# A change to a kernel

A Trainium2 kernel in Tile. Each change is traced through the code before it is run; then its result is given, and at the end why.

## The inputs

From the reference program:

~~~python
D_MODEL = 2048
BATCH = 1
SEQ = 256
DEPTH = 1
MOBA_HEADS = 8
MOBA_HEAD_DIM = 128
MOBA_WIDTH = MOBA_HEADS * MOBA_HEAD_DIM
MOBA_BLOCK = 256
MOBA_TOPK = 3
MOBA_Q_CHUNK = 64
PARTIAL_ROPE_DIM = MOBA_HEAD_DIM // 4
MLA_HEADS = 8
MLA_NOPE_DIM = 128
MLA_ROPE_DIM = 64
MLA_V_DIM = 128
MLA_Q_RANK = 512
MLA_KV_RANK = 256
MLA_WIDTH = MLA_HEADS * MLA_V_DIM
MLA_Q_BLOCK = 128
ROPE_THETA = 500000.0
D_FF = -(-8 * D_MODEL // (3 * 256)) * 256
EPS = 1e-6
N_BRANCHES = 2
IN_SIZES = (MOBA_WIDTH, MOBA_WIDTH, MOBA_WIDTH, MLA_Q_RANK, MLA_KV_RANK, MLA_ROPE_DIM, N_BRANCHES * D_MODEL)
IN_COLS = sum(IN_SIZES)
kernel_name = "hybrid_moba_mla_gated_block"
_drawn_inputs = setup_inputs
def setup_inputs(seed: int = 0) -> dict:
    key = jax.random.key(seed)
    ks = jax.random.split(key, 17)
    def dense(k, shape, fan_in):
        return jax.random.normal(k, shape, jnp.float32) * (fan_in ** -0.5)
    def gain(k, shape):
        return 1.0 + 0.02 * jax.random.normal(k, shape, jnp.float32)
    L = DEPTH
    return {
        "x": jax.random.normal(ks[0], (BATCH, SEQ, D_MODEL), jnp.float32),
        "positions": jnp.broadcast_to(jnp.arange(SEQ, dtype=jnp.int32), (BATCH, SEQ)),
        "attn_norm": gain(ks[1], (L, D_MODEL)),
        "w_in": dense(ks[2], (L, D_MODEL, IN_COLS), D_MODEL),
        "q_norm": gain(ks[3], (L, MLA_Q_RANK)),
        "w_uq": dense(ks[4], (L, MLA_Q_RANK, MLA_HEADS * (MLA_NOPE_DIM + MLA_ROPE_DIM)), MLA_Q_RANK),
        "kv_norm": gain(ks[5], (L, MLA_KV_RANK)),
        "w_ukv": dense(ks[6], (L, MLA_KV_RANK, MLA_HEADS * (MLA_NOPE_DIM + MLA_V_DIM)), MLA_KV_RANK),
        "w_branch_a": dense(ks[7], (L, MOBA_WIDTH, D_MODEL), MOBA_WIDTH),
        "w_branch_b": dense(ks[8], (L, MLA_WIDTH, D_MODEL), MLA_WIDTH),
        "w_out": dense(ks[9], (L, D_MODEL, D_MODEL), D_MODEL),
        "ffn_norm": gain(ks[10], (L, D_MODEL)),
        "w_gate": dense(ks[11], (L, D_MODEL, D_FF), D_MODEL),
        "w_up": dense(ks[12], (L, D_MODEL, D_FF), D_MODEL),
        "w_down": dense(ks[13], (L, D_FF, D_MODEL), D_FF),
        "final_norm": gain(ks[14], (D_MODEL,)),
    }
def setup_inputs(seed=0):
    import zlib
    import numpy as np
    out = dict(_drawn_inputs(seed))
    spreads = {}
    factors = {'attn_norm': 8.0, 'q_norm': 8.0, 'kv_norm': 8.0, 'ffn_norm': 3.927, 'final_norm': 2.786}
    for name, (base, spread) in spreads.items():
        noise = np.random.default_rng([zlib.crc32(name.encode()), seed]).standard_normal(out[name].shape)
        drawn = base * np.exp(spread * noise) if base else spread * noise
        out[name] = __import__('jax').numpy.asarray(drawn.astype(out[name].dtype))
    for name, factor in factors.items():
        out[name] = (out[name] * factor).astype(out[name].dtype)
    return out
~~~

## The kernel

This version passes the check below. Parts that the changes do not touch are left out, as marked.

~~~python
import math
from contextlib import ExitStack
import numpy as np
import concourse.bass as bass
import concourse.tile as tile
from concourse import mybir
from concourse._compat import with_exitstack
from concourse.masks import make_identity
F32 = mybir.dt.float32
F32R = mybir.dt.float32r
I32 = mybir.dt.int32
AF = mybir.ActivationFunctionType
OP = mybir.AluOpType
P = 128
NT = 2
S = NT * P
D = 2048
DFF = 5632
HEADS = 8
QR, KVR, ROPE = 512, 256, 64
THETA = 500000.0
EPS = 1e-6
BIG = -3.0e38
SC_A = 128 ** -0.5
SC_B = 192 ** -0.5
CQ0 = 3 * 1024
CKV0 = CQ0 + QR
GA0 = CKV0 + KVR + ROPE
GB0 = GA0 + D
RAWS = 4
AHEAD = 3
START = 8
TAIL = 4
TSLOTS = 33
RAWS2 = 2
SEVEN_FIRST = "1 5 2 3 6 4 7 a20 a22 a30 a32 b20 b22 b30 b32"
BETWEEN = "1 a20 5 2 a22 3 6 a30 4 7 a32 b20 b22 b30 b32"
DOWN = "a20 a22 a30 a32 1 5 a40 2 3 a42 6 4 7 b20 b22 b30 b32 b40 b42"
def _inv2pi_parts():
    from fractions import Fraction
    digits = "0.15915494309189533576888376337251436203445964574045644874766734405889679763422653509"
    r = Fraction(digits)
    parts = []
    for _ in range(5):
        e = math.floor(math.log2(float(abs(r))))
        q = Fraction(2) ** (e - 10)
        c = q * (r // q)
        parts.append(float(c))
        r -= c
    return parts
@with_exitstack
def block_kernel(ctx: ExitStack, tc, x, positions, attn_norm, w_in, q_norm, w_uq, kv_norm, w_ukv,
                 w_branch_a, w_branch_b, w_out, ffn_norm, w_gate, w_up, w_down, final_norm,
                 inv_freq, out):
    nc = tc.nc
    ctx.enter_context(tc.manual_schedule())
    consts = ctx.enter_context(tc.tile_pool(name="consts", bufs=1))
    rawp = ctx.enter_context(tc.tile_pool(name="raw", bufs=RAWS))
    splitp = ctx.enter_context(tc.tile_pool(name="split", bufs=AHEAD + 1))
    tpool = ctx.enter_context(tc.tile_pool(name="big", bufs=TSLOTS))
    attn_ctx = ctx.enter_context(ExitStack())
    work = attn_ctx.enter_context(tc.tile_pool(name="work", bufs=2))
    psum = ctx.enter_context(tc.tile_pool(name="psum", bufs=4, space=bass.MemoryType.PSUM))
    def const(shape, name, dt=F32):
        return consts.tile(shape, dt, name=name)
    def acon(shape, name, dt=F32):
        return work.tile(shape, dt, name=name, tag=name, bufs=1)
    def big(shape, name, dt=F32):
        assert int(np.prod(shape[1:])) == 1024
        return tpool.tile(shape, dt, name=name, tag="T")
    def tps(shape, name, tag="tp"):
        return psum.tile(shape, F32, name=name, tag=tag)
# ... lines 73 to 77 left out
    def load_x(c0, n, eng):
        eng.dma_start(xt[c0 // 512][:, :, c0 % 512:c0 % 512 + n],
                      x[:, c0:c0 + n].rearrange("(t p) n -> p t n", p=P))
# ... lines 81 to 87 left out
    invf = const([P, 32], "invf")
    gcol = {"attn": 0, "q": 0, "kv": 4, "ffn": 6}
    def load_gain(key, g):
        n = g.shape[0] // P
        nc.sync.dma_start(grow[key != "attn"][gcol[key]:gcol[key] + n, :], g.rearrange("(k p) -> k p", p=P))
# ... lines 93 to 100 left out
    def gains(i):
        g = gT[i] = const([P, P], f"gT{i}")
        gps = tps([P, P], f"gps{i}")
        nc.tensor.transpose(gps, grow[i], ident)
        nc.vector.tensor_copy(g, gps)
    def gain(key, k):
        return gT[key != "attn"][:, gcol[key] + k: gcol[key] + k + 1]
    L = {}
    def rstd(ss, n, name, apart=False):
        v, r, t = [const([P, NT], name + x) for x in ("_v", "", "_t")]
        def root():
            nc.vector.tensor_reduce(out=v, in_=ss, axis=mybir.AxisListType.X, op=OP.add)
            nc.vector.tensor_scalar(v, v, 1.0 / n, EPS, op0=OP.mult, op1=OP.add)
            if apart:
                later(1, lambda: nc.scalar.activation(t, v, AF.Sqrt))
            else:
                nc.scalar.activation(t, v, AF.Sqrt)
        def invert():
            nc.vector.reciprocal(r, t)
            nc.vector.tensor_mul(t, r, r)
            nc.vector.tensor_mul(t, t, v)
            nc.vector.tensor_scalar(t, t, -0.5, 1.5, op0=OP.mult, op1=OP.add)
            nc.vector.tensor_mul(r, r, t)
        L[name[5:] + "_v"] = v
        return r, root, invert
    junk = const([P, 512], "junk", mybir.dt.bfloat16)
    def sumsq(src, acc):
        nc.scalar.activation(junk[:, :src.shape[-1]], src, AF.Square, accum_out=acc)
    def split_out(src, hi, lo, scale=None):
        if scale is None:
            nc.scalar.copy(hi, src)
            nc.vector.tensor_sub(lo, src, f32(hi))
        else:
            nc.scalar.mul(hi, src, scale)
            nc.vector.scalar_tensor_tensor(lo, src, scale, f32(hi), op0=OP.mult, op1=OP.subtract)
    def transpose4(nat, hi, lo, name, key=None, k0=0, nk=4, j0=0, first=False):
        for j in range(j0, nk, 2):
            tp = tps([P, 2, S], f"{name}_tp{j}")
            for k in range(2):
                for t in range(NT):
                    nc.tensor.transpose(tp[:, k, t * P:(t + 1) * P],
                                        nat[:, t, (j + k) * P:(j + k + 1) * P], ident)
            if key is None:
                split_out(tp, hi[:, j:j + 2, :], lo[:, j:j + 2, :])
            else:
                gk = [gain(key, k0 + j + k) for k in range(2)]
                for k in range(2):
                    if first:
                        nc.vector.tensor_scalar(hi[:, j + k, :], tp[:, k, :], gk[k], None, op0=OP.mult)
                    else:
                        nc.scalar.mul(hi[:, j + k, :], tp[:, k, :], gk[k])
                for k in range(2):
                    nc.vector.scalar_tensor_tensor(lo[:, j + k, :], tp[:, k, :], gk[k], f32(hi[:, j + k, :]),
                                                   op0=OP.mult, op1=OP.subtract)
    def spread(d, nat, hi, lo, name, key=None, k0=0):
        for i in range(2):
            later(d + i, lambda i=i: transpose4(nat, hi, lo, name, key, k0, 2 * i + 2, 2 * i))
    def turned(nat, F, name, j, key=None, k0=0, tag="tp"):
        tp = tps([P, 2, S], f"{name}_tp{j}", tag)
        for k in range(2):
            for t in range(NT):
                nc.tensor.transpose(tp[:, k, t * P:(t + 1) * P], nat[:, t, (j + k) * P:(j + k + 1) * P], ident)
        if key is None:
            nc.scalar.copy(F[:, j:j + 2, :], tp)
        else:
            for k in range(2):
                nc.scalar.mul(F[:, j + k, :], tp[:, k, :], gain(key, k0 + j + k))
    def cut(F, name):
        hi, lo = [big([P, 4, S], name + x, F32R) for x in "hl"]
        nc.scalar.copy(hi, F)
        nc.vector.tensor_sub(lo, F, f32(hi))
        return hi, lo
    def row_sums(F0, F1, name):
        q = [big([P, 2, 4, P], f"{name}q{i}") for i in range(2)]
        o = [[big([P, 2, 4, P], f"{name}q{i}{x}", F32R) for x in "hl"] for i in range(2)]
        a11, a12, a21, a22 = F0[:, :, 0:P], F1[:, :, 0:P], F0[:, :, P:S], F1[:, :, P:S]
        v = nc.vector
        def add():
            v.tensor_add(q[0][:, 0], a21, a22)
            v.tensor_sub(q[0][:, 1], q[0][:, 0], a11)
            v.tensor_sub(q[1][:, 0], a11, a21)
            v.tensor_sub(q[1][:, 1], a12, q[0][:, 1])
        def finish():
            for i in range(2):
                nc.scalar.copy(o[i][0], q[i])
                v.tensor_sub(o[i][1], q[i], f32(o[i][0]))
        return o, add, finish
    def rope(o1, o2, x1, x2, c, s, shape, name):
        ts = [work.tile(shape, F32, name=f"{name}_{i}", tag=f"rope{i}", bufs=1) for i in range(4)]
        nc.vector.tensor_mul(ts[0], x1, c)
        nc.vector.tensor_mul(ts[1], x2, s)
        nc.vector.tensor_mul(ts[2], x2, c)
        nc.vector.tensor_mul(ts[3], x1, s)
        nc.vector.tensor_sub(o1, ts[0], ts[1])
        nc.vector.tensor_add(o2, ts[2], ts[3])
    rt = {}
    def rope_tables():
# ... lines 198 to 214 left out
        def angles():
            v.tensor_copy(posf, posi)
            for t in range(NT):
                v.tensor_scalar(a[:, t, :], invf, posf[:, t:t + 1], None, op0=OP.mult)
            v.tensor_copy(ah, a)
            v.tensor_sub(al, a, ahf)
        def products():
            for i, (src, j) in enumerate([(ahf, 0), (ahf, 1), (ahf, 2), (al, 0), (al, 1)]):
                v.tensor_scalar(f[:, i], src, c[j], None, op0=OP.mult)
            v.tensor_copy(n_i, scr[:, 0:320])
            v.tensor_copy(n_f, n_i)
            v.tensor_sub(scr[:, 0:320], scr[:, 0:320], n_f)
        def sums():
            v.tensor_add(acc, fl[:, 2], fl[:, 4])
            for src, j in ((ahf, 3), (ahf, 4), (al, 2), (al, 3)):
                v.scalar_tensor_tensor(acc, src.rearrange("p t f -> p (t f)"), c[j], acc, op0=OP.mult, op1=OP.add)
            for i in (1, 3, 0):
                v.tensor_add(acc, acc, fl[:, i])
        def wrap():
            v.tensor_scalar(scr[:, 704:768], acc, 0.25, None, op0=OP.add)
            v.tensor_copy(ti, tf)
            v.tensor_copy(tn, ti)
            v.tensor_sub(tf, tf, tn)
        def fold():
            for op, back in ((OP.is_gt, OP.subtract), (OP.is_lt, OP.add)):
                v.tensor_scalar(tn, tf, 0.5 if op == OP.is_gt else -0.5, None, op0=op)
                v.tensor_tensor(tf, tf, tn, op=back)
            v.tensor_scalar(tf, tf, 0.49999997, -0.49999997, op0=OP.min, op1=OP.max)
        def sines():
            nc.scalar.activation(sc.rearrange("p a t f -> p (a t f)"), tf, AF.Sin, scale=2.0 * math.pi)
            for i in range(2):
                v.tensor_copy(sa[:, i], sc[:, i].rearrange("p t (f two) -> p t f two", two=2)[:, :, :, 0])
        return [angles, products, sums, wrap, fold, sines]
    jobs = []
    def job(w, kt, lhs, done, name):
        jobs.append(dict(w=w, kt=kt, n=w.shape[1], lhs=lhs, done=done, name=name))
    def pair(w, kt, ops, begin, name, order):
        jobs.append(dict(w=w, kt=kt, ops=ops, begin=begin, name=name, order=order))
    later_q = {}
    now = [0]
    def later(d, fn):
        later_q.setdefault(now[0] + d, []).append(fn)
    def lhs_of(tiles_hi, tiles_lo):
        return lambda kt, t: (tiles_hi[kt // 4][:, kt % 4, t * P:(t + 1) * P],
                              tiles_lo[kt // 4][:, kt % 4, t * P:(t + 1) * P])
    ssx = const([P, NT, 4], "ssx")
    xh = [big([P, 4, S], f"xh{c}", F32R) for c in range(4)]
    xl = [big([P, 4, S], f"xl{c}", F32R) for c in range(4)]
    R = {}
    def x_piece(i):
        c, j = divmod(i, 2)
        transpose4(xt[c], xh[c], xl[c], f"xT{c}", "attn", 4 * c, 2 * j + 2, 2 * j, first=i == 0)
    def x_squares(c):
        for t in range(NT):
            sumsq(xt[c][:, t, :], ssx[:, t, c:c + 1])
    xlhs = lhs_of(xh, xl)
    win = lambda c0, n: w_in[:, c0:c0 + n]
    def scaled(ps, nat, r, eng="v"):
        for t in range(NT):
            if eng == "v":
                nc.vector.tensor_scalar(nat[:, t], ps[t], r[:, t:t + 1], None, op0=OP.mult)
            else:
                nc.scalar.mul(nat[:, t], ps[t], r[:, t:t + 1])
    R["x"], x_root, x_invert = rstd(ssx, D, "rstd_x")
# ... lines 279 to 281 left out
    def cq_done(ps):
        nat = big([P, NT, 512], "cq")
        L["cqh"], L["cql"] = [big([P, 4, S], n, F32R) for n in ("cqh", "cql")]
        def leave():
            scaled(ps, nat, R["x"])
            for t in range(NT):
                sumsq(nat[:, t, :], ssq[:, t])
        later(3, leave)
        spread(6, nat, L["cqh"], L["cql"], "cqT", "q")
        later(6, q_root)
        later(8, q_invert)
# ... lines 293 to 302 left out
        def rotate():
            rope(krn[:, :, 0:32], krn[:, :, 32:64], a[:, :, 0:32], a[:, :, 32:64], rt["cos"], rt["sin"],
                 [P, NT, 32], "krope")
            for i in range(2):
                nc.scalar.copy(krs[:, :, 0, i, :], krn)
            for i in range(2):
                nc.vector.tensor_sub(krs[:, :, 1, i, :], krn, f32(krs[:, :, 0, 0, :]))
        def turn():
            tp = tps([P, 2, S], "kr_tp")
            for l in range(2):
                for t in range(NT):
                    nc.tensor.transpose(tp[:, l, t * P:(t + 1) * P],
                                        f32(krs[:, t, l]).rearrange("p i d -> p (i d)"), ident)
            nc.scalar.copy(kr, tp)
# ... lines 317 to 322 left out
    def gate_done(key, c):
        def done(ps):
            nat = gates[key, c] = big([P, NT, 512], f"g{key}{c}")
            scaled(ps, nat, R["x"])
        return done
    def sigmoid(key, c):
        g = gates[key, c]
        nc.scalar.activation(g, g, AF.Sigmoid)
    yT = {}
    PT = [acon([P, 2, 512], f"PT{i}", F32R) for i in range(2)]
    for p in PT:
        nc.gpsimd.memset(f32(p[:, :, 0:P]), 0.0)
    def attention(branch, h, passes, v_of, scale, d1=3, d2=2):
        st = {}
        def stage_s():
            ps = tps([P, NT, S], f"s{branch}{h}")
# ... lines 339 to 342 left out
            s = work.tile([P, 384], F32, name=f"sm{branch}{h}", tag="s")
            mx = work.tile([P, NT], F32, name=f"mx{branch}{h}", tag="mx")
            rs = work.tile([P, NT], F32, name=f"rs{branch}{h}", tag="rs")
            sl = (slice(0, P), slice(P, 384))
            nc.vector.tensor_add(s[:, sl[0]], ps[:, 0, :P], maskf[:, sl[0]])
            for t, src, add in ((0, ps[:, 0, P:], s[:, sl[0]]), (1, ps[:, 1, :], maskf[:, sl[1]])):
                nc.vector.tensor_tensor_reduce(out=s[:, sl[t]], in0=src, in1=add, scale=1.0,
                                               scalar=BIG, op0=OP.add, op1=OP.max, accum_out=mx[:, t:t + 1])
            nc.vector.tensor_scalar(mx, mx, -scale, None, op0=OP.mult)
            for t in range(NT):
                nc.scalar.activation(s[:, sl[t]], s[:, sl[t]], AF.Exp, bias=mx[:, t:t + 1], scale=scale,
                                     accum_out=rs[:, t:t + 1])
            nc.vector.reciprocal(rs, rs)
            for t in range(NT):
                nc.vector.tensor_scalar(s[:, sl[t]], s[:, sl[t]], rs[:, t:t + 1], None, op0=OP.mult)
            st["p"] = s
            later(d1, stage_t)
        def stage_t():
            s = st["p"]
            tp = tps([P, 384], f"pT{branch}{h}")
            for i, j in enumerate((2, 0, 1)):
                nc.tensor.transpose(tp[:, i * P:(i + 1) * P], s[:, j * P:(j + 1) * P], ident)
            pt = st["pt"] = PT[h % 2]
            split_out(tp, pt[:, 0, P:512], pt[:, 1, P:512])
            later(d2, stage_y)
        def stage_y():
            yp = tps([P, S], f"y{branch}{h}")
            pt = st["pt"]
            i = 0
            for kt in range(NT):
                vh, vl = v_of(kt)
                r = slice(256, 512) if kt == 0 else slice(0, 256)
                for l, q in ((vh, 0), (vl, 0), (vh, 1)):
                    nc.tensor.matmul(yp, lhsT=l, rhs=pt[:, q, r], start=i == 0, stop=i == 5)
                    i += 1
            yh, yl = yT[branch]
            split_out(yp, yh[h // 4][:, h % 4, :], yl[h // 4][:, h % 4, :])
        stage_s()
    def scores(t, lh, ll, k):
        if t == 0:
            return [(l, k[:, :, 0:P]) for l in (lh, ll)]
        return [(lh, k[:, 0]), (lh, k[:, 1]), (ll, k[:, 0])]
    def new_y(b):
        yT[b] = ([big([P, 4, S], f"y{b}h{i}", F32R) for i in range(2)],
                 [big([P, 4, S], f"y{b}l{i}", F32R) for i in range(2)])
    def uq_done(c):
        def done(ps):
# ... lines 390 to 393 left out
            qrn = work.tile([P, NT, 2, ROPE], F32, name=f"qrn{c}", tag="qrn", bufs=1)
            qrs = work.tile([P, NT * 2, 2, ROPE], F32R, name=f"qrs{c}", tag="qrs", bufs=1)
# ... lines 396 to 399 left out
            def rotate():
                for t in range(NT):
                    cs = rt["cos"][:, t, None, :].to_broadcast([P, 2, 32])
                    sn = rt["sin"][:, t, None, :].to_broadcast([P, 2, 32])
                    rope(qrn[:, t, :, 0:32], qrn[:, t, :, 32:64], hv[:, t, :, 128:160], hv[:, t, :, 160:192],
                         cs, sn, [P, 2, 32], f"qrope{c}{t}")
                flat = qrn.rearrange("p t h d -> p (t h) d")
                split_out(flat, qrs[:, :, 0], qrs[:, :, 1])
            def nope_T():
                tp = tps([P, 2, S], f"qn_tp{c}")
                for j in range(2):
                    for t in range(NT):
                        nc.tensor.transpose(tp[:, j, t * P:(t + 1) * P], nat[:, t, j * 192:j * 192 + P], ident)
                split_out(tp, qn[:, 0], qn[:, 1])
            def rope_T():
                tp = tps([P, 2, S], f"qr_tp{c}")
                for j in range(2):
                    for t in range(NT):
                        nc.tensor.transpose(tp[:, j, t * P:(t + 1) * P],
                                            f32(qrs[:, 2 * t + j]).rearrange("p l d -> p (l d)"), ident)
                nc.scalar.copy(qr, tp)
            later(2, nope_T)
            later(4, rotate)
            later(6, rope_T)
        return done
    def ukv_done(c):
        def done(ps):
            kn = work.tile([P, NT, 2, P], F32, name=f"kn{c}", tag="kn", bufs=1)
# ... lines 428 to 435 left out
            def go():
                tp = tps([P, 2, S], f"kn_tp{c}")
                for j in range(2):
                    for t in range(NT):
                        nc.tensor.transpose(tp[:, j, t * P:(t + 1) * P], kn[:, t, j, :], ident)
                split_out(tp, kT[:, 0], kT[:, 1])
# ... lines 442 to 444 left out
            for j in range(2):
                later(7 + 3 * j, lambda j=j: mla_head(c, j))
        return done
    def mla_head(c, j):
        qn, kn, qr, kr, v = L["qn", c], L["kn", c], L["qr", c // 2][:, c % 2], L["kr"], L["v", c]
        def passes(t):
            q = slice(t * P, (t + 1) * P)
            rope_part = [(qr[:, j, q], kr[:, :, 0:P])] if t == 0 else [(qr[:, j, q], kr[:, l]) for l in range(2)]
            return scores(t, qn[:, 0, j, q], qn[:, 1, j, q], kn[:, :, j]) + rope_part
        attention("b", 2 * c + j, passes,
                  lambda kt: (v[:, 0, kt, j * P:(j + 1) * P], v[:, 1, kt, j * P:(j + 1) * P]), SC_B)
    def qk_done(key, c):
        def done(ps):
# ... lines 458 to 460 left out
            def rotate(t):
                cs = rt["cos_a"][:, t, None, :].to_broadcast([P, 4, 16])
                sn = rt["sin_a"][:, t, None, :].to_broadcast([P, 4, 16])
                rope(hv[:, t, :, 0:16], hv[:, t, :, 16:32], hv[:, t, :, 0:16], hv[:, t, :, 16:32],
                     cs, sn, [P, 4, 16], f"{key}rope{c}{t}")
            if key == "q":
                T = L[key, c] = [big([P, 4, S], f"{key}T{l}{c}", F32R) for l in "hl"]
            else:
                T = L[key, c] = [big([P, 2, 2, S], f"{key}T{i}{c}", F32R) for i in range(2)]
            for t in range(NT):
                later(4 + t, lambda t=t: rotate(t))
            if key == "q":
                spread(7, nat, T[0], T[1], f"{key}T{c}")
            else:
                for i in range(2):
                    later(7 + i, lambda i=i: transpose4(nat[:, :, 256 * i:], T[i][:, 0], T[i][:, 1],
                                                        f"{key}T{c}{i}", nk=2))
        return done
    def v_done(c):
        def done(ps):
            hi, lo = L["va", c] = [big([P, NT, 512], f"va{l}{c}", F32R) for l in "hl"]
            for t in range(NT):
                split_out(ps[t], hi[:, t], lo[:, t], R["x"][:, t:t + 1])
            if c == 0:
                new_y("a")
            for j in range(4):
                later(2 + 4 * j, lambda j=j: moba_head(c, j))
        return done
    def moba_head(c, j):
        (qh, ql), kt, (vh, vl) = L["q", c], L["k", c], L["va", c]
        def passes(t):
            q = slice(t * P, (t + 1) * P)
            return scores(t, qh[:, j, q], ql[:, j, q], kt[j // 2][:, :, j % 2])
        attention("a", 4 * c + j, passes,
                  lambda kt: (vh[:, kt, j * P:(j + 1) * P], vl[:, kt, j * P:(j + 1) * P]), SC_A)
    def wb_done(c):
        def done(ps):
            g = gates["b", c]
            for t in range(NT):
                nc.vector.tensor_mul(g[:, t], ps[t], g[:, t])
        return done
    mF, mop = {}, {}
    hop, hF, aF, aop = {}, {}, {}, {}
    ssh = const([P, NT, 4], "ssh")
    ssf = const([P, NT, 4], "ssf")
    R["h"], h_root, h_invert = rstd(ssh, D, "rstd_h", True)
    R["h0"], h0_root, h0_invert = rstd(ssh[:, :, 0:1], 512, "rstd_h0", True)
    hs = const([P, NT], "hs")
    def wa_done(c):
        def done(ps):
            a, b = gates["a", c], gates["b", c]
            for t in range(NT):
                nc.vector.tensor_mul(a[:, t], ps[t], a[:, t])
            nc.vector.tensor_add(b, a, b)
            if c < 2:
                mF[c] = big([P, 4, S], f"mF{c}")
                for i in range(2):
                    later(2 + i, lambda i=i: turned(b, mF[c], f"mT{c}", 2 * i))
                def ready():
                    mop[c] = cut(mF[c], f"m{c}")
                    if c == 1:
                        mop["s"], add, finish = row_sums(mF[0], mF[1], "m")
                        later(1, add)
                        later(2, finish)
                later(4, ready)
            else:
                mop[c] = [big([P, 4, S], f"m{c}{x}", F32R) for x in "hl"]
                spread(2, b, *mop[c], f"mT{c}")
        return done
    def h_leaves(c, ps, keys):
        h = xt[c]
        for t in range(NT):
            nc.vector.tensor_add(h[:, t], ps[keys[t]], h[:, t])
            sumsq(h[:, t], ssh[:, t, c:c + 1])
        d = (6, 7, 1, 2)[c]
        if c == 0:
            later(2, h0_root)
            later(5, h0_invert)
        st = {}
        def rows():
            st["n"] = big([P, NT, 512], f"hr{c}")
            for t in range(NT):
                nc.scalar.mul(st["n"][:, t], h[:, t], R["h0"][:, t:t + 1])
            hF[c] = big([P, 4, S], f"hF{c}")
        def ready():
            hop[c] = cut(hF[c], f"h{c}")
            if c == 1:
                hop["s"], add, finish = row_sums(hF[0], hF[1], "h")
                later(1, add)
                later(2, finish)
        later(d, rows)
        for i in range(2):
            later(d + 2 + i, lambda i=i: turned(st["n"], hF[c], f"hT{c}", 2 * i, "ffn", 4 * c))
        later(d + 4, ready)
        if c == 3:
            later(1, h_root)
            later(4, h_invert)
            def both():
                nc.vector.tensor_mul(hs, L["h0_v"], R["h0"])
                nc.vector.tensor_mul(hs, hs, R["h"])
            later(5, both)
    def alone(jb, A, B):
        ps, pos = jb["accs"], jb["pos"]
        for u, dst, key in (("P1", A[:, 0], "22"), ("P5", B[:, 1], "12"), ("P6", B[:, 0], "22"), ("P7", A[:, 1], "22")):
            later(pos[u], lambda dst=dst, key=key: nc.scalar.copy(dst, ps[key]))
    def to_residual(jb, j, name):
        A, B = big([P, NT, 512], f"{name}A{j}"), big([P, NT, 512], f"{name}B{j}")
        alone(jb, A, B)
        for i, x in enumerate((A, B)):
            later(jb["pos"]["P7"] + 1 + i, lambda i=i, x=x: nc.vector.tensor_add(xt[2 * j + i], xt[2 * j + i], x))
    def wout_begin(j):
        def begin(jb):
            ps, pos = jb["accs"], jb["pos"]
            to_residual(jb, j, "wo")
            later(pos["a"] + 1, lambda: h_leaves(2 * j, ps, ("11", "21")))
            later(pos["b"], lambda: h_leaves(2 * j + 1, ps, ("12", "22")))
        return begin
    def gu_begin(c):
        def begin(jb):
            ps, pos = jb["accs"], jb["pos"]
            A, B = big([P, NT, 512], f"ga{c}"), big([P, NT, 512], f"up{c}")
            alone(jb, A, B)
            def gate():
                for t, k in enumerate(("11", "21")):
                    nc.vector.tensor_add(A[:, t], ps[k], A[:, t])
                    nc.scalar.activation(A[:, t], A[:, t], AF.Silu, scale=hs[:, t:t + 1])
                for t in range(NT):
                    nc.scalar.mul(A[:, t], A[:, t], hs[:, t:t + 1])
            def up():
                for t, k in enumerate(("12", "22")):
                    nc.vector.tensor_add(B[:, t], ps[k], B[:, t])
                    nc.vector.tensor_mul(A[:, t], A[:, t], B[:, t])
                aF[c] = big([P, 4, S], f"aF{c}")
            later(pos["a"] + 1, gate)
            later(pos["b"], up)
            for i in range(2):
                later(pos["b"] + 3 + i, lambda i=i: turned(A, aF[c], f"aT{c}", 2 * i))
        return begin
    def load_gfin():
        gf = L["gf"] = [big([P, 2, 512], f"gf{i}") for i in range(2)]
        for i in range(2):
            nc.sync.dma_start(gf[i].rearrange("p a b -> p (a b)"),
                              final_norm[i * 1024:(i + 1) * 1024].partition_broadcast(P))
    vf = const([P, NT], "vf")
    o_dram = out.rearrange("(t p) n -> p t n", p=P)
    def dn_begin(j):
        def begin(jb):
            ps, pos = jb["accs"], jb["pos"]
            to_residual(jb, j, "dn")
            def leave(i):
                h = xt[2 * j + i]
                for t in range(NT):
                    nc.vector.tensor_add(h[:, t], ps[("11", "21", "12", "22")[2 * i + t]], h[:, t])
                    sumsq(h[:, t], ssf[:, t, 2 * j + i:2 * j + i + 1])
                later(3, lambda: nc.vector.tensor_mul(h, h, L["gf"][j][:, i, None, :].to_broadcast([P, NT, 512])))
            if j == 0:
                later(pos["a"], lambda: leave(0))
                later(pos["b"], lambda: leave(1))
        return begin
    def begin_norm():
        nc.vector.tensor_reduce(out=vf, in_=ssf[:, :, 0:2], axis=mybir.AxisListType.X, op=OP.add)
        nc.vector.tensor_scalar(vf, vf, EPS * D, None, op0=OP.add)
        nc.scalar.activation(warm, warm, AF.Sqrt)
    def last_slab(t, ps):
        h, sq = xt[2][:, t], ssf[:, t, 2:3]
        nc.vector.tensor_add(h, ps, h)
        sumsq(h, sq)
        nc.vector.tensor_mul(h, h, L["gf"][1][:, 0])
        nc.vector.tensor_add(vf[:, t:t + 1], vf[:, t:t + 1], sq)
    def last_done(t, ps):
        h, g = xt[3], L["gf"][1][:, 1]
        v, r, u, ss = [const([P, n], f"{x}_f{t}") for x, n in (("v", 1), ("r", 1), ("u", 1), ("ss", 2))]
        for i in range(2):
            sl = slice(256 * i, 256 * i + 256)
            nc.vector.tensor_add(h[:, t, sl], ps[:, sl], h[:, t, sl])
            sumsq(h[:, t, sl], ss[:, i:i + 1])
        nc.vector.tensor_scalar(v, ss[:, 0:1], ss[:, 1:2], vf[:, t:t + 1], op0=OP.add, op1=OP.add)
        nc.scalar.activation(u, v, AF.Sqrt, scale=1.0 / D)
        nc.vector.reciprocal(r, u)
        nc.vector.scalar_tensor_tensor(u, r, v, r, op0=OP.mult, op1=OP.mult)
        nc.vector.tensor_scalar(u, u, -0.5 / D, 1.5, op0=OP.mult, op1=OP.add)
        nc.vector.tensor_mul(r, r, u)
        for c in (0, 1, 3, 2):
            hc = xt[c][:, t]
            if c == 0:
                nc.vector.tensor_scalar(hc, hc, r, None, op0=OP.mult)
            elif c == 3:
                nc.vector.scalar_tensor_tensor(hc, hc, r, g, op0=OP.mult, op1=OP.mult)
            else:
                nc.scalar.mul(hc, hc, r)
            nc.sync.dma_start(o_dram[:, t, c * 512:(c + 1) * 512], hc)
    job(win(CQ0, QR), 16, xlhs, cq_done, "cq")
    def gate_job(key, c):
        job(win((GA0 if key == "a" else GB0) + 512 * c, 512), 16, xlhs, gate_done(key, c), f"g{key}{c}")
    gate_job("b", 0)
    job(win(CKV0, KVR + ROPE), 16, xlhs, ckv_done, "ckv")
# ... lines 657 to 660 left out
    for c in range(4):
        job(w_uq[:, 384 * c:384 * (c + 1)], 4,
            lambda kt, t: (L["cqh"][:, kt, t * P:(t + 1) * P], L["cql"][:, kt, t * P:(t + 1) * P]),
            uq_done(c), f"uq{c}")
        job(w_ukv[:, 512 * c:512 * (c + 1)], 2,
            lambda kt, t: (L["ckv"][:, 0, kt, t * P:(t + 1) * P], L["ckv"][:, 1, kt, t * P:(t + 1) * P]),
            ukv_done(c), f"ukv{c}")
        fill[c]()
    job(win(2048, 512), 16, xlhs, v_done(0), "v0")
    ylhs = lambda b: (lambda kt, t: lhs_of(*yT[b])(kt, t))
    for c in range(4):
        job(w_branch_b[:, 512 * c:512 * (c + 1)], 8, ylhs("b"), wb_done(c), f"wb{c}")
    job(win(512, 512), 16, xlhs, qk_done("q", 1), "q1")
    job(win(1536, 512), 16, xlhs, qk_done("k", 1), "k1")
    job(win(2560, 512), 16, xlhs, v_done(1), "v1")
    for c in range(4):
        gate_job("a", c)
    for c in range(4):
        job(w_branch_a[:, 512 * c:512 * (c + 1)], 8, ylhs("a"), wa_done(c), f"wa{c}")
    slabs = lambda w, j: [w[:, 512 * c:512 * (c + 1)] for c in (2 * j, 2 * j + 1)]
    for j in range(2):
        pair(slabs(w_out, j), 16, mop, wout_begin(j), f"wo{j}", (SEVEN_FIRST, BETWEEN)[j])
    for c in range(11):
        pair((w_gate[:, 512 * c:512 * (c + 1)], w_up[:, 512 * c:512 * (c + 1)]), 16, hop, gu_begin(c), f"gu{c}",
             BETWEEN if c else SEVEN_FIRST)
    for j in range(2):
        pair(slabs(w_down, j), 44, aop, dn_begin(j), f"dn{j}", DOWN)
    groups, steps = [], []
    def add_group(w, k0, nk):
        groups.append((w, k0, nk))
        return len(groups) - 1
    def add_step(jb, g, off, mm, pre=None, tag=None):
        steps.append(dict(job=jb, g=g, off=off, mm=mm, src=len(steps), pre=pre,
                          read=off == 2 and tag in ("P1", "P5", "P6", "P7")))
        if tag is not None:
            jb.setdefault("pos", {})[tag] = len(steps) - jb["step0"]
    def normal_lhs(jb, k0, t):
        return lambda k: jb["lhs"](k0 + k, t)
    def block(ops, c, k0, t):
        return lambda k: [x[:, k0 + k, t * P:(t + 1) * P] for x in ops[c]]
    def row_sum(ops, i, k0):
        return lambda k: [x[:, i % 2, k0 + k] for x in ops["s"][i // 2]]
    def pair_steps(jb):
        ops, n = jb["ops"], jb["kt"] // 4
        order = jb["order"].split()
        done = max(int(u[1]) for u in order if u[0] in "ab") + 1
        G = {}
        def get(x, c):
            if (x, c) not in G:
                G[x, c] = add_group(jb["w"][x], 4 * c, 4)
        for u in order:
            for x, c in {"1": ((0, 0), (1, 0)), "5": ((0, 1), (1, 1))}.get(u, (("ab".find(u[0]), int(u[-2:-1] or 0)),)):
                if x >= 0:
                    get(x, c)
        for c in range(done, n):
            get(0, c)
            get(1, c)
        sub = lambda o, x, y: (lambda: nc.vector.tensor_sub(raws[G[o]], raws[G[x]], raws[G[y]]))
        def seven(name, key, src, lhs, pre=None):
            for k0 in (0, 2):
                add_step(jb, G[src], k0, [(key, lhs(k0))], pre if k0 == 0 else None, name)
        def eight(x, c, k0, tag=None):
            keys = ("11", "21") if x == 0 else ("12", "22")
            add_step(jb, G[x, c], k0, [(keys[t], block(ops, c, k0, t)) for t in range(NT)], None, tag)
        A = lambda c, t: (lambda k0: block(ops, c, k0, t))
        S_ = lambda i: (lambda k0: row_sum(ops, i - 1, k0))
        T1, T2 = sub((1, 0), (1, 0), (0, 0)), sub((1, 0), (1, 1), (1, 0))
        T3, T4 = sub((0, 0), (1, 0), (0, 0)), sub((0, 1), (0, 1), (1, 0))
        products = {"1": ("22", (0, 0), A(0, 0), T1), "5": ("12", (1, 0), S_(1)), "2": ("11", (0, 1), A(1, 0), T2),
                    "3": ("12", (1, 1), S_(4), T3), "6": ("22", (1, 0), S_(2), T4), "4": ("21", (0, 1), A(1, 1)),
                    "7": ("22", (0, 0), S_(3))}
        for u in order:
            if u in products:
                seven("P" + u, *products[u])
            else:
                eight("ab".index(u[0]), int(u[1]), int(u[2]), u[0])
        for c in range(done, n):
            for x, k0 in ((0, 0), (0, 2), (1, 0), (1, 2)) if c == n - 1 else ((0, 0), (1, 0), (0, 2), (1, 2)):
                eight(x, c, k0, "ab"[x])
    for jb in jobs:
        jb["step0"] = len(steps)
        if "begin" in jb:
            pair_steps(jb)
            continue
        k0 = 0
        while k0 < jb["kt"]:
            nk = min(2 if len(groups) < 2 else 4, jb["kt"] - k0)
            g = add_group(jb["w"], k0, nk)
            for k in range(k0, k0 + nk, 2):
                add_step(jb, g, k - k0, [(t, normal_lhs(jb, k, t)) for t in range(NT)])
            k0 += nk
    tail = steps[-TAIL:]
    steps[-TAIL:] = [dict(st, mm=st["mm"][t:t + 1]) for t in range(NT) for st in tail]
    step_of = {jb["name"]: jb["step0"] for jb in jobs}
    for s, st in enumerate(steps):
        jb = st["job"]
        for key, _ in st["mm"]:
            jb.setdefault("first", {}).setdefault(key, s)
            jb.setdefault("last", {})[key] = s
    def at(name, d, fn):
        later_q.setdefault(step_of[name] + d, []).append(fn)
    raws, splits, uses = {}, {}, {}
    for s, st in enumerate(steps):
        if st["src"] == s:
            uses[st["g"]] = uses.get(st["g"], 0) + 1
    n_loaded, home = [0], {}
    def load(pool=rawp):
        g = n_loaded[0]
        if g >= len(groups):
            return
        n_loaded[0] += 1
        w, k0, nk = groups[g]
        home[g] = pool
        t = pool.tile([P, 4, 512], F32, name=f"raw{g}", tag="raw")
        v = t[:, :nk, :w.shape[1]]
        nc.sync.dma_start(v, w[k0 * P:(k0 + nk) * P, :].rearrange("(k p) n -> p k n", p=P))
        raws[g] = v
    def split(s):
        if s >= len(steps) or steps[s]["src"] != s:
            return
        st = steps[s]
        g = st["g"]
        if st["pre"]:
            st["pre"]()
        v = raws[g][:, st["off"]:st["off"] + 2, :]
        n = v.shape[-1]
        hi = splitp.tile([P, 2, 512], F32R, name=f"wh{s}", tag="wh")[:, :, :n]
        lo = splitp.tile([P, 2, 512], F32R, name=f"wl{s}", tag="wl")[:, :, :n]
        nc.scalar.copy(hi, v)
        nc.vector.tensor_sub(lo, v, f32(hi))
        splits[s] = (hi, lo)
        uses[g] -= 1
        if uses[g] == 0:
            del raws[g]
            load(home[g])
# ... lines 796 to 805 left out
    nc.sync.dma_start(invf, inv_freq.partition_broadcast(P))
    for key, g in (("q", q_norm), ("kv", kv_norm), ("ffn", ffn_norm)):
        load_gain(key, g)
    gains(0)
    x_piece(0)
    ready = [0]
    def split_until(s):
        while ready[0] <= s:
            split(ready[0])
            ready[0] += 1
    split_until(1)
    for i in range(1, 8):
        at("cq", i - 1, lambda i=i: x_piece(i))
    at("cq", 7, lambda: gains(1))
    angles, products, sums, wrap, fold, sines = rope_tables()
    for name, i, fn in (("gb0", 1, angles), ("gb0", 3, products), ("gb0", 4, sums), ("gb1", 1, wrap),
                        ("gb1", 3, fold), ("gb1", 4, sines)):
        at(name, i, fn)
    for c in range(4):
        at("cq", 3 + c, lambda c=c: x_squares(c))
        at("wb0", c, lambda c=c: sigmoid("b", c))
        at("wa0", c, lambda c=c: sigmoid("a", c))
    at("cq", 8, x_root)
    at("cq", 9, x_invert)
    def close_attention():
        attn_ctx.close()
        more = ctx.enter_context(tc.tile_pool(name="raw2", bufs=RAWS2, reuse_waits="tile"))
        for _ in range(RAWS2):
            load(more)
    at("wa0", 0, close_attention)
    def feed(j, c):
        def go():
            aop[c] = cut(aF[c], f"d{j}_{c}")
        return go
    def feed_sums():
        aop["s"], add, finish = row_sums(aF[0], aF[1], "d")
        add()
        later(2, finish)
    for j in range(2):
        at(f"dn{j}", -4, feed(j, 2))
        at(f"dn{j}", -2, feed(j, 3))
        at(f"dn{j}", 6, feed(j, 4))
        for c in range(5, 11):
            at(f"dn{j}", 26 + 4 * (c - 5) - 4, feed(j, c))
    for i in range(2):
        at("dn0", i, feed(0, i))
    at("dn0", 2, feed_sums)
    at("dn0", 30, load_gfin)
    at("dn1", 40, begin_norm)
    for s, st in enumerate(steps):
        now[0] = s
        jb = st["job"]
        if s == jb["step0"]:
            jb["accs"] = {}
            if "begin" in jb:
                jb["begin"](jb)
        if s >= START:
            split_until(s + AHEAD)
        while later_q.get(s):
            later_q[s].pop(0)()
        later_q.pop(s, None)
        if s < START:
            split_until(s + 2)
        hi, lo = splits[st["src"]]
        n = hi.shape[-1]
        accs = jb["accs"]
        for key, _ in st["mm"]:
            if jb["first"][key] == s:
                accs[key] = psum.tile([P, 512], F32, name=f"acc{s}_{key}", tag="acc")[:, :n]
        for i in range(2):
            for k in range(2):
                for key, lhs in st["mm"]:
                    nc.tensor.matmul(accs[key], lhsT=lhs(k)[i], rhs=hi[:, k],
                                     start=i == 0 and k == 0 and jb["first"][key] == s, stop=False,
                                     skip_group_check="begin" in jb)
        for key, lhs in st["mm"]:
            for k in range(2):
                nc.tensor.matmul(accs[key], lhsT=lhs(k)[0], rhs=lo[:, k], start=False,
                                 stop=(st["read"] or jb["last"][key] == s) and k == 1,
                                 skip_group_check="begin" in jb)
        if "begin" not in jb:
            if jb["last"][1] == s:
                jb["done"](accs)
        elif jb is jobs[-1]:
            for key, _ in st["mm"]:
                if jb["last"][key] == s and key in ("11", "12", "21", "22"):
                    (last_slab if key[1] == "1" else last_done)(int(key[0]) - 1, accs[key])
    for s in sorted(later_q):
        assert not later_q[s], s
_INS = ["x", "positions", "attn_norm", "w_in", "q_norm", "w_uq", "kv_norm", "w_ukv", "w_branch_a", "w_branch_b",
        "w_out", "ffn_norm", "w_gate", "w_up", "w_down", "final_norm"]
def kernel(**inputs):
    import concourse.bacc as _bacc
# ... lines 899 to 907 left out
    for name, a in arrays.items():
        args.append(nc.dram_tensor(name, a.shape, mybir.dt.from_np(a.dtype), kind="ExternalInput").ap())
    args.append(nc.dram_tensor("out_0_dram", (S, D), F32, kind="ExternalOutput").ap())
# ... lines 911 to 915 left out
~~~

## The check

Each version is built for the chip and then run in the instruction-level simulator with its race detector on. The run must end, and the outputs must be finite and agree with the reference within bounds. A version can fail by a data race, a semaphore race, a deadlock, NaN or inf, wrong values, a read of memory that it has not written, or a refusal by the build. The simulator fills memory that was never written with NaN and refuses most reads of bytes that still belong to an earlier tile. Tile gives a tile its slot at its first write; tiles of one tag take their slots in the order in which the code first writes them, while other ready work may be reordered; a deadlock over slots is found when the kernel is built. The race detector takes semaphore waits and drains, with what follows from them, as order. Queue order serves between TensorE's matmuls and transposes, except in the row-tile case below; on another engine it does not order a compute instruction's write after an earlier compute instruction's read, whatever the distance. It also counts as data races, when nothing orders them, two engines on one PSUM bank and 32-partition quadrant, reads included; two matmuls from different row tiles of one tiling mode into one bank and quadrant; and two Pool instructions in which different Q7 cores both read or both write the same 16 partitions, the cores being counted from each operand's start partition. A wait on an engine's compute instruction covers its earlier compute instructions. Most reads of SBUF or PSUM bytes last written under another tensor's name are refused, padding included.

## Change 1, to the kernel above

~~~diff
--- before.py
+++ after.py
@@ -33,9 +33,9 @@
 TAIL = 4
 TSLOTS = 33
 RAWS2 = 2
-SEVEN_FIRST = "1 5 2 3 6 4 7 a20 a22 a30 a32 b20 b22 b30 b32"
-BETWEEN = "1 a20 5 2 a22 3 6 a30 4 7 a32 b20 b22 b30 b32"
-DOWN = "a20 a22 a30 a32 1 5 a40 2 3 a42 6 4 7 b20 b22 b30 b32 b40 b42"
+PLAIN_FIRST = "a00 a02 a10 a12 1 2 5 6 3 4 7 b00 b02 b10 b12"
+BETWEEN = "1 a00 2 5 a02 6 3 a10 4 7 a12 b00 b02 b10 b12"
+DOWN = "a00 a02 a10 a12 a20 a22 1 2 a50 5 6 a52 3 4 7 b00 b02 b10 b12 b20 b22 b50 b52"
 def _inv2pi_parts():
     from fractions import Fraction
     digits = "0.15915494309189533576888376337251436203445964574045644874766734405889679763422653509"
@@ -248,8 +248,8 @@
     jobs = []
     def job(w, kt, lhs, done, name):
         jobs.append(dict(w=w, kt=kt, n=w.shape[1], lhs=lhs, done=done, name=name))
-    def pair(w, kt, ops, begin, name, order):
-        jobs.append(dict(w=w, kt=kt, ops=ops, begin=begin, name=name, order=order))
+    def pair(w, kt, ops, begin, name, region, order):
+        jobs.append(dict(w=w, kt=kt, ops=ops, begin=begin, name=name, region=region, order=order))
     later_q = {}
     now = [0]
     def later(d, fn):
@@ -512,14 +512,14 @@
             for t in range(NT):
                 nc.vector.tensor_mul(a[:, t], ps[t], a[:, t])
             nc.vector.tensor_add(b, a, b)
-            if c < 2:
+            if c >= 2:
                 mF[c] = big([P, 4, S], f"mF{c}")
                 for i in range(2):
                     later(2 + i, lambda i=i: turned(b, mF[c], f"mT{c}", 2 * i))
                 def ready():
                     mop[c] = cut(mF[c], f"m{c}")
-                    if c == 1:
-                        mop["s"], add, finish = row_sums(mF[0], mF[1], "m")
+                    if c == 3:
+                        mop["s"], add, finish = row_sums(mF[2], mF[3], "m")
                         later(1, add)
                         later(2, finish)
                 later(4, ready)
@@ -532,7 +532,7 @@
         for t in range(NT):
             nc.vector.tensor_add(h[:, t], ps[keys[t]], h[:, t])
             sumsq(h[:, t], ssh[:, t, c:c + 1])
-        d = (6, 7, 1, 2)[c]
+        d, e = ((8, 4), (8, 4), (1, 2), (1, 1))[c]
         if c == 0:
             later(2, h0_root)
             later(5, h0_invert)
@@ -544,14 +544,14 @@
             hF[c] = big([P, 4, S], f"hF{c}")
         def ready():
             hop[c] = cut(hF[c], f"h{c}")
-            if c == 1:
-                hop["s"], add, finish = row_sums(hF[0], hF[1], "h")
+            if c == 3:
+                hop["s"], add, finish = row_sums(hF[2], hF[3], "h")
                 later(1, add)
                 later(2, finish)
         later(d, rows)
         for i in range(2):
-            later(d + 2 + i, lambda i=i: turned(st["n"], hF[c], f"hT{c}", 2 * i, "ffn", 4 * c))
-        later(d + 4, ready)
+            later(d + e + i, lambda i=i: turned(st["n"], hF[c], f"hT{c}", 2 * i, "ffn", 4 * c))
+        later(d + e + 2, ready)
         if c == 3:
             later(1, h_root)
             later(4, h_invert)
@@ -679,12 +679,12 @@
         job(w_branch_a[:, 512 * c:512 * (c + 1)], 8, ylhs("a"), wa_done(c), f"wa{c}")
     slabs = lambda w, j: [w[:, 512 * c:512 * (c + 1)] for c in (2 * j, 2 * j + 1)]
     for j in range(2):
-        pair(slabs(w_out, j), 16, mop, wout_begin(j), f"wo{j}", (SEVEN_FIRST, BETWEEN)[j])
+        pair(slabs(w_out, j), 16, mop, wout_begin(j), f"wo{j}", (2, 3), (PLAIN_FIRST, BETWEEN)[j])
     for c in range(11):
         pair((w_gate[:, 512 * c:512 * (c + 1)], w_up[:, 512 * c:512 * (c + 1)]), 16, hop, gu_begin(c), f"gu{c}",
-             BETWEEN if c else SEVEN_FIRST)
+             (2, 3), BETWEEN if c else PLAIN_FIRST)
     for j in range(2):
-        pair(slabs(w_down, j), 44, aop, dn_begin(j), f"dn{j}", DOWN)
+        pair(slabs(w_down, j), 44, aop, dn_begin(j), f"dn{j}", (3, 4), DOWN)
     groups, steps = [], []
     def add_group(w, k0, nk):
         groups.append((w, k0, nk))
@@ -703,32 +703,33 @@
     def pair_steps(jb):
         ops, n = jb["ops"], jb["kt"] // 4
         order = jb["order"].split()
-        done = max(int(u[1]) for u in order if u[0] in "ab") + 1
+        r0, r1 = jb["region"]
+        done = max([r1] + [int(u[1]) for u in order if u[0] in "ab"]) + 1
         G = {}
         def get(x, c):
             if (x, c) not in G:
                 G[x, c] = add_group(jb["w"][x], 4 * c, 4)
         for u in order:
-            for x, c in {"1": ((0, 0), (1, 0)), "5": ((0, 1), (1, 1))}.get(u, (("ab".find(u[0]), int(u[-2:-1] or 0)),)):
+            for x, c in {"1": ((0, r0), (1, r0)), "2": ((0, r1), (1, r1))}.get(u, (("ab".find(u[0]), int(u[-2:-1] or 0)),)):
                 if x >= 0:
                     get(x, c)
         for c in range(done, n):
             get(0, c)
             get(1, c)
         sub = lambda o, x, y: (lambda: nc.vector.tensor_sub(raws[G[o]], raws[G[x]], raws[G[y]]))
-        def seven(name, key, src, lhs, pre=None):
-            for k0 in (0, 2):
-                add_step(jb, G[src], k0, [(key, lhs(k0))], pre if k0 == 0 else None, name)
+        def seven(name, key, src, lhs, *pre):
+            for k0, before in zip((0, 2), (*pre, None, None)):
+                add_step(jb, G[src], k0, [(key, lhs(k0))], before, name)
         def eight(x, c, k0, tag=None):
             keys = ("11", "21") if x == 0 else ("12", "22")
             add_step(jb, G[x, c], k0, [(keys[t], block(ops, c, k0, t)) for t in range(NT)], None, tag)
         A = lambda c, t: (lambda k0: block(ops, c, k0, t))
         S_ = lambda i: (lambda k0: row_sum(ops, i - 1, k0))
-        T1, T2 = sub((1, 0), (1, 0), (0, 0)), sub((1, 0), (1, 1), (1, 0))
-        T3, T4 = sub((0, 0), (1, 0), (0, 0)), sub((0, 1), (0, 1), (1, 0))
-        products = {"1": ("22", (0, 0), A(0, 0), T1), "5": ("12", (1, 0), S_(1)), "2": ("11", (0, 1), A(1, 0), T2),
-                    "3": ("12", (1, 1), S_(4), T3), "6": ("22", (1, 0), S_(2), T4), "4": ("21", (0, 1), A(1, 1)),
-                    "7": ("22", (0, 0), S_(3))}
+        T1, T2 = sub((1, r0), (1, r0), (0, r0)), sub((1, r0), (1, r1), (1, r0))
+        T3, T4 = sub((0, r0), (1, r0), (0, r0)), sub((0, r1), (0, r1), (1, r0))
+        products = {"1": ("22", (0, r0), A(r0, 0), T1), "2": ("11", (0, r1), A(r1, 0)), "5": ("12", (1, r0), S_(1)),
+                    "6": ("22", (1, r0), S_(2), lambda: (T2(), T3()), T4), "3": ("12", (1, r1), S_(4)),
+                    "4": ("21", (0, r1), A(r1, 1)), "7": ("22", (0, r0), S_(3))}
         for u in order:
             if u in products:
                 seven("P" + u, *products[u])
@@ -838,18 +839,19 @@
             aop[c] = cut(aF[c], f"d{j}_{c}")
         return go
     def feed_sums():
-        aop["s"], add, finish = row_sums(aF[0], aF[1], "d")
+        aop["s"], add, finish = row_sums(aF[3], aF[4], "d")
         add()
         later(2, finish)
     for j in range(2):
-        at(f"dn{j}", -4, feed(j, 2))
-        at(f"dn{j}", -2, feed(j, 3))
-        at(f"dn{j}", 6, feed(j, 4))
-        for c in range(5, 11):
-            at(f"dn{j}", 26 + 4 * (c - 5) - 4, feed(j, c))
+        at(f"dn{j}", -4, feed(j, 0))
+        at(f"dn{j}", -2, feed(j, 1))
+        at(f"dn{j}", 0, feed(j, 2))
+        at(f"dn{j}", 7, feed(j, 5))
+        for c in range(6, 11):
+            at(f"dn{j}", 30 + 4 * (c - 6) - 4, feed(j, c))
     for i in range(2):
-        at("dn0", i, feed(0, i))
-    at("dn0", 2, feed_sums)
+        at("dn0", 1 + i, feed(0, 3 + i))
+    at("dn0", 3, feed_sums)
     at("dn0", 30, load_gfin)
     at("dn1", 40, begin_norm)
     for s, st in enumerate(steps):
~~~

### Trace

1. Diff in order.
 - The order strings become PLAIN_FIRST, BETWEEN and DOWN: plain blocks 0, 1 (and 2, 5 in DOWN) surround the seven products.
 - `pair` gains `region`.
 - `wa_done`: blocks 2, 3 now get `mF`, `cut` and `row_sums`. Blocks 0, 1 take `spread`. Tag "T".
 - `h_leaves`: delays `d, e`. Row sums come from hF[2], hF[3].
 - Call sites: regions (2,3), (2,3), (3,4).
 - `pair_steps`: r0/r1, a new product order, T2 and T3 before P6's first half and T4 before its second. Touches the raw slots.
 - Feeds for dn0/dn1 and `feed_sums` on aF[3], aF[4].
 - `wout_begin`, `gu_begin`, `alone` and `dn_begin` are not touched.

2. Algebra of the products. B11=G(0,r0), B12=G(1,r0), B21=G(0,r1), B22=G(1,r1). P1 splits B11, and its pre makes (1,r0)=B12-B11=T1. P2 splits B21. P5 splits T1. P6's first pre makes (1,r0)=B22-T1=T2, then (0,r0)=T2-B11=B22-B12=T3. Does T3 destroy B11 too soon? P1's two splits are already issued, and P7 is the only later user. Does T4 reach P6's data? T4=B21-T2 goes to (0,r1), whose P2 splits are done, and it reads (1,r0) before that group's last use is counted. `zip((0, 2), (*pre, None, None))` gives P1 (T1, None), P2 (None, None) and P6 (T2+T3, T4). Sound.

3. Partial sums in PSUM. "22" holds P1, then P1+P6, then +P7. "12" holds P5 until P3. P6 lies between P5 and P3, and every b unit follows P7, so the `alone` copies at pos P1, P5, P6, P7 see the right sums. They come before the next matmul on their key at these positions.

4. Raw slots, six in flight. PLAIN_FIRST local groups: a0=0, a1=1, B11=2, B12=3, B21=4, B22=5, b0=6, b1=7. Loaded at the start: 0..5. a0 frees and loads 6; a1 loads 7. P6 needs 5, present, and frees 3. P3 frees 5, P4 frees 4, P7 frees 2. BETWEEN: B11=0, B12=1, a0=2, B21=3, B22=4, a1=5: all present at the start. DOWN: B22 is 6, loaded when a0 is freed; a5 is 7, loaded when a1 is freed. No missing `raws` key and no slot cycle.

5. Are left operands ready?
 - wo0: wa3's `done` runs at wo0-1, so its `turned` calls run at 1 and 2, `ready` at 3, add at 4, finish at 5. P1 starts at 4 with mop[2], P2 at 6 with mop[3], P5 at 8 with the sums. In time.
 - gu0: the block-2 leave at wo1+19 gives rows 20, turned 22 and 23, ready 24 = gu0+2, used at 4. The block-3 leave at gu0+0 gives ready at gu0+4, used at 6. Its sums finish at gu0+6, used at 8.
 - dn0: aop[3] at 1, used at 6; aop[5] at 7, used at 10; aop[6] at 26, used at 30; aop[10] at 42, used at 46. All in time.

6. T slots in dn0. Near step 13: xt 4 (if it is in this pool; its lines are left out), aF 9 (3 and 4 end at step 3), aop 0..5 is 12, sums 4, A and B 2: total 31 of 33. Step 5: 4+9+10+2+4=29. Step 30 with gf: below 31. The pool does not overflow there.

7. When do accumulators leave? `wout_begin` has `later(pos["a"] + 1, lambda: h_leaves(2 * j, ps, ("11", "21")))`; `gu_begin` has `later(pos["a"] + 1, gate)`. pos comes from `jb.setdefault("pos", {})[tag] = len(steps) - jb["step0"]`, so it is the count after the last unit of that tag.
 - BETWEEN: 1(2) a00(3) 2(5) 5(7) a02(8) 6(10) 3(12) a10(13) 4(15) 7(17) a12(18). pos["a"]=18, after P2, P4 and P7. Right.
 - DOWN: the tail c=10 sets a=48, b=50. Right.
 - PLAIN_FIRST: a00..a12 are steps 0..3, so pos["a"]=4. Then P1=6, P2=8, P5=10, P6=12, P3=14, P4=16, P7=18, and b=22. With done=4 and n=4 no later a unit is added, so 4 stands.
 Under SEVEN_FIRST a was 18 and P7 was 14, so the leave fell after everything.

8. wo0 with pos["a"]=4. `h_leaves(0)` runs at step 5. "11" then holds only blocks 0 and 1; P2 adds its part at 6 and 7, and "21" lacks P4 (steps 14 and 15). These later sums are never read again for xt[0]; only A is added at 19. The row copy at 13 even precedes that addition. So xt[0] is wrong but finite, for certain. Whether reading the still-open group (no `stop` there) is itself objected to is not shown.

9. gu0 also uses PLAIN_FIRST. `gate` runs at gu0+5: `nc.vector.tensor_add(A[:, t], ps[k], A[:, t])`. Who writes A before it? `A, B = big(...)` writes nothing. In `alone`, A[:,0] is copied at pos P1=6 and A[:,1] at pos P7=18. Both are later in the issued code, and dependencies follow code order, so no wait can bring these copies ahead. The add reads a new tile with no writer: its bytes are unwritten or belong to the slot's earlier tile.

10. A second read in the same `gate`: `scale=hs[:, t:t + 1]`. `hs` is written in `both`, queued by h_leaves(3) at wo1+22 = gu0+0 with `later(5, both)`. The begin of gu0 runs before that step's queue, so `gate` stands ahead of `both` in the list of gu0+5. hs is therefore read before its only writer too.

11. Ranking. The wo0 fault gives finite wrong numbers, visible only in the final comparison. The gu0 read of A without a writer is certain on every schedule and stops the run before that comparison. Slots, raw groups and algebra closed cleanly. The forecast is a refused read of unwritten or stale tile bytes in gu0's `gate`, with wrong values behind it.

Verdict before the run: it reads memory that it has not written, or goes out of bounds (chance of passing: 3 in 100).

### Result

The version read memory that it had not written, or went out of bounds.

~~~text
RuntimeError: Attempt to read data for sbuf tensor ga0_5145 (id: 826) accessed memory that's potentially conflicting with
  - woB0_4448 (line 70, id: 701)
~~~

## Trying a fix

Step 9, from step 7's pos["a"]=4, found this. The message's ga0_5145 (id 826) is gu0's A, read at gu0+5 before any copy; woB0_4448 (id 701, line 70) is wo0's B, the slot's earlier tile. The leave must follow P7, also for steps 8 and 10.

~~~diff
--- before.py
+++ after.py
@@ -739,4 +739,5 @@
             for x, k0 in ((0, 0), (0, 2), (1, 0), (1, 2)) if c == n - 1 else ((0, 0), (1, 0), (0, 2), (1, 2)):
                 eight(x, c, k0, "ab"[x])
+        jb["pos"]["a"] = max(jb["pos"]["a"], jb["pos"]["P7"])
     for jb in jobs:
         jb["step0"] = len(steps)
~~~

PLAIN_FIRST now leaves at 19: both copies into A, P2, P4, the residual addition of A and hs at gu0+5 precede it. BETWEEN keeps 18 and DOWN 48. In wo0 the row copy moves to wo1+5, after h0_invert at wo1+2, and block 0 is ready at wo1+11. T demand should stay below 33, by count about 31 late in the gate jobs. A hidden fault in slots or left-out lines is the main risk. Chance of passing: 88 in 100.

The patched version passed the check.

The pass confirms that the late leave closes the refused read. The patched version was not run on a chip. It cures the fault: `gate` and `h_leaves` now follow the copies and sums they need, and only the premature leave is given up. Using the maximum in `wout_begin` and `gu_begin` would also serve. The forecast's figure of 31 slots for the gate jobs is too high: 31 is step 6's count for step 13 of dn0, and by the printed lines the gu jobs need at most 28 (`xt` 4, `hop` 8, its sums 4, `aF` 10, A and B 2). Both counts place `xt` in the pool, though its allocation is left out.

## Why change 1 failed

The deciding rule comes from the check: most reads of a tile's bytes before that tile is written are refused. Tile's dependencies follow the code's order, so no wait can bring a later writer ahead. Before the change the last a unit of each pair job came after its products, so `pos["a"]` was never below `pos["P7"]`, and one number stood for the sums "11" and "21" and the copies into A. By the code a chip would be harmed as well: incomplete sums would enter the residual (not run).

The trace in hindsight. The forecast was right. Steps 7 and 9 decided it and hold: they set the position of the leave against those of the copies. Step 6 counted `xt` from left-out lines, and said so; the patched version builds with the same slot demand there. Step 8 left open whether reading a group without `stop` is refused: the run got past wo0 to ga0, so it was not stopped there. The wrong sums of step 8 and the early read of `hs` in step 10 are real in the failing code. The patched version has neither: leave and gate both run at step 19 of their jobs, while `both` runs at gu0+5.

To carry over. When a change reorders units whose last position schedules a readout, recompute that position for every order string and compare it with each unit that adds to the sums and each copy that fills the tile read there.
